# A change to a kernel

A Trainium2 kernel in raw Bass. Each change is traced through the code before it is run; then its result is given, and at the end why.

## The inputs

From the reference program:

~~~python
D_MODEL = 1024
BATCH = 1
SEQ = 512
DEPTH = 1
CHUNK = 64
CONV_CH = 512
CONV_WIDTH = 31
N_HEADS = 8
HEAD_DIM = 64
N_KV = 2
ATTN_W = N_HEADS * HEAD_DIM
IDX_HEADS = 8
IDX_DIM = 32
TOPK_MAX = 256
Q_BLOCK = 128
REL_BUCKETS = 32
REL_MAX_DIST = 128
N_GROUPS = 4
EXPERTS_PER_GROUP = 8
N_EXPERTS = N_GROUPS * EXPERTS_PER_GROUP
EXPERT_FF = 256
TOP_IN_GROUP = 2
EPS = 1e-6
SPLITS = (2 * CONV_CH, ATTN_W, N_KV * HEAD_DIM, N_KV * HEAD_DIM,
          IDX_HEADS * IDX_DIM, IDX_DIM, IDX_HEADS, D_MODEL, D_MODEL)
IN_COLS = 2 * CONV_CH + ATTN_W + 2 * N_KV * HEAD_DIM + IDX_HEADS * IDX_DIM + IDX_DIM + IDX_HEADS + 2 * D_MODEL
kernel_name = "hybrid_conv_dsa_hmoe_block"
_drawn_inputs = setup_inputs
def setup_inputs(seed: int = 0) -> dict:
    key = jax.random.key(seed)
    ks = jax.random.split(key, 24)
    nrm = lambda k, shape, scale: jax.random.normal(k, shape, jnp.float32) * scale
    D = D_MODEL
    return {
        "x": nrm(ks[0], (BATCH, SEQ, D), 1.0),
        "g_mix": 1.0 + nrm(ks[1], (DEPTH, D), 0.01),
        "w_in": nrm(ks[2], (DEPTH, D, IN_COLS), D ** -0.5),
        "conv_w": nrm(ks[3], (DEPTH, CONV_WIDTH, CONV_CH), CONV_WIDTH ** -0.5),
        "conv_b": nrm(ks[4], (DEPTH, CONV_CH), 0.01),
        "conv_ln_g": 1.0 + nrm(ks[5], (DEPTH, CONV_CH), 0.01),
        "conv_ln_b": nrm(ks[6], (DEPTH, CONV_CH), 0.01),
        "w_conv_out": nrm(ks[7], (DEPTH, CONV_CH, D), CONV_CH ** -0.5),
        "w_attn_out": nrm(ks[8], (DEPTH, ATTN_W, D), ATTN_W ** -0.5),
        "w_out": nrm(ks[9], (DEPTH, D, D), D ** -0.5),
        "rel_bias": nrm(ks[10], (REL_BUCKETS, N_HEADS), 0.5),
        "g_ffn": 1.0 + nrm(ks[11], (DEPTH, D), 0.01),
        "w_group_router": nrm(ks[12], (DEPTH, D, N_GROUPS), D ** -0.5),
        "b_group_router": nrm(ks[13], (DEPTH, N_GROUPS), 0.01),
        "w_expert_router": nrm(ks[14], (DEPTH, N_GROUPS, D, EXPERTS_PER_GROUP), D ** -0.5),
        "b_expert_router": nrm(ks[15], (DEPTH, N_GROUPS, EXPERTS_PER_GROUP), 0.01),
        "w_e_gate": nrm(ks[16], (DEPTH, N_EXPERTS, D, EXPERT_FF), D ** -0.5),
        "w_e_up": nrm(ks[17], (DEPTH, N_EXPERTS, D, EXPERT_FF), D ** -0.5),
        "w_e_down": nrm(ks[18], (DEPTH, N_EXPERTS, EXPERT_FF, D), EXPERT_FF ** -0.5),
        "g_final": 1.0 + nrm(ks[19], (D,), 0.01),
    }
def setup_inputs(seed=0):
    import zlib
    import numpy as np
    out = dict(_drawn_inputs(seed))
    spreads = {}
    factors = {'conv_ln_g': 16.42,
     'conv_ln_b': 15.753,
     'b_group_router': 23.119,
     'b_expert_router': 15.564,
     'g_final': 32.144,
     'g_mix': 3.13,
     'conv_b': 2.685,
     'g_ffn': 5.189}
    for name, (base, spread) in spreads.items():
        noise = np.random.default_rng([zlib.crc32(name.encode()), seed]).standard_normal(out[name].shape)
        drawn = base * np.exp(spread * noise) if base else spread * noise
        out[name] = __import__('jax').numpy.asarray(drawn.astype(out[name].dtype))
    for name, factor in factors.items():
        out[name] = (out[name] * factor).astype(out[name].dtype)
    return out
~~~

## The kernel

This version passes the check below. Parts that the changes do not touch are left out, as marked.

~~~python
from contextlib import ExitStack
import numpy as np
import concourse.bass as bass
from concourse import mybir
F32 = mybir.dt.float32
BF16 = mybir.dt.bfloat16
F32R = mybir.dt.float32r
I32 = mybir.dt.int32
U32 = mybir.dt.uint32
ALU = mybir.AluOpType
ACT = mybir.ActivationFunctionType
AX = mybir.AxisListType.X
P = 128
BANK = 512
NEG = -3.0e38
MASKED = -1.0e30
EPS = 1e-6
CHUNK = 64
HEAD_DIM = 64
TOPK = 128
BIG_ROW = 4096
BUCKET_STARTS = [0, 1, 2, 3, 4, 5, 6, 7, 8, 12, 16, 23, 32, 46, 64, 91]
def bucket_runs(lowest, highest):
    ends = [s - 1 for s in BUCKET_STARTS[1:]] + [1 << 20]
    runs = []
    for k in range(15, -1, -1):
        runs.append((-ends[k], -max(BUCKET_STARTS[k], 1), 16 + k))
    for k in range(16):
# ... lines 29 to 34 stand in the diff
    return ap.unsqueeze(axis).to_broadcast(shape)
def build(nc, x, g_mix, w_in, conv_w, conv_b, conv_ln_g, conv_ln_b, w_conv_out, w_attn_out, w_out,
          rel_bias, g_ffn, w_gr, b_gr, w_er, b_er, w_e_gate, w_e_up, w_e_down, g_final, out):
    _, T, D = x.shape
    TB = T // P
    KD = D // P
    C = conv_w.shape[2]
    CC = C // P
    TAPS = conv_w.shape[1]
    PAD = TAPS - 1
    H = rel_bias.shape[1]
    NG, EG = w_er.shape[1], w_er.shape[3]
    NE = NG * EG
    FF = w_e_gate.shape[3]
# ... lines 49 to 54 stand in the diff
    LW = NG + NE
    QI0 = 2 * C + H * HEAD_DIM + 2 * P
    KI0 = QI0 + IH * ID
    GATE0 = KI0 + ID + IH
    NSMALL = ID + IH
    h2_dram = nc.dram_tensor("h2_rows", (T, D), F32).ap()
# ... lines 61 to 67 stand in the diff
        def sem(name):
            return ctx.enter_context(nc.semaphore(name))
        bank = [ctx.enter_context(nc.psum_tensor(f"bank{i}", [P, BANK], F32)) for i in range(8)]
        REG = 2 * 3 * 2048
        r0 = sb("region0", [P, REG])
        r0_at = nc.sbuf_base - 4 * REG
        r1 = sb("region1", [P, REG])
        r1_at = nc.sbuf_base - 4 * REG
        region = [r0, r1]
        win = [r0[:, s * 2048:(s + 1) * 2048].rearrange("p (k n) -> p k n", k=KD) for s in range(2)]
        relu = r0[:, 4096:8192].rearrange("p (u n) -> p u n", u=8)
        prob = [r0[:, 4096 + s * 2048:6144 + s * 2048].rearrange("p (r n) -> p r n", r=4) for s in range(2)]
        wao = r0[:, 0:4096].rearrange("p (k n) -> p k n", k=CC)
        wco = r0[:, 8192:12288].rearrange("p (k n) -> p k n", k=CC)
# ... lines 82 to 89 stand in the diff
        gA, gB = gates[:, 0:KD, :], gates[:, KD:2 * KD, :]
        h2row = gates[:, 0:KD, :].rearrange("p k n -> p (k n)").rearrange("p (b n) -> p b n", b=TB)
        def part(name, shape, at_):
            return nc.alloc_sbuf_tensor_at(name, shape, F32R, offset=at_).ap()
# ... lines 94 to 97 left out
        ki_part = part("ki_part", [P, 2, T], gates_at + 4 * 2048)
        o_part = part("o_part", [P, 2, CC, T], r0_at + 4 * 4096)
        s_part = part("s_part", [P, 2, CC, T], r1_at + 4 * 4096)
# ... lines 101 to 134 stand in the diff
        part1 = sb("part1", [P, 1])
        blkcode = sb("blkcode", [P, 2 * TB])
        half_tiles = sb("half_tiles", [P, NE])
        rev = sb("rev", [P, EG])
        mhalf = sb("mhalf", [P, 1])
        cvrow = gflat[0:TAPS + 3, 5504:5504 + C]
# ... lines 141 to 147 stand in the diff
        rs = sb("rs", [P, 3, TB])
        m8 = sb("m8", [P, 8])
# ... lines 150 to 157 left out
        gluf = glu[:, :, :].rearrange("p c n -> p (c n)")
        cut = [0]
# ... lines 160 to 176 left out
        tab = sb("tab", [P, PAIRS + 1], I32)
        posc = sb("posc", [P, 2 * TB])
        hic = sb("hic", [P, 2 * TB])
        posi = sb("posi", [P, 2 * TB], I32)
# ... lines 181 to 190 stand in the diff
        toki = sb("toki", [P, MAXT], I32)
        sidx = sb("sidx", [P, MAXT], U32)
        gidx = sb("gidx", [P, MAXT + RING + 1], U32)
# ... lines 194 to 197 left out
        ld_x = [sem(f"ld_x{b}") for b in range(TB)]
        ld_rows = sem("ld_rows")
        ld_gmix = sem("ld_gmix")
        ld_relb = sem("ld_relb")
        ld_win = [sem("ld_win0"), sem("ld_win1")]
        ld_small = sem("ld_small")
        ld_wco = sem("ld_wco")
        ld_wao = sem("ld_wao")
        ld_wout = [sem("ld_wout0"), sem("ld_wout1")]
        ld_router = sem("ld_router")
        ld_gbc = sem("ld_gbc")
# ... lines 209 to 216 stand in the diff
        st_out = sem("st_out")
# ... lines 218 to 224 stand in the diff
            ys_free rows_ready xg_ready sidx_copy""".split()
        S = {n: sem(n) for n in names}
# ... lines 227 to 230 left out
        NPROJ = 1 + 2 * len(pair_col)
        AO0, CO0, WO0 = NPROJ, NPROJ + KD, NPROJ + 2 * KD
        WO1 = WO0 + KD // 2
        NUNIT = WO0 + KD
        FREE0 = 21
# ... lines 236 to 253 left out
        def pair_at(s):
            return (s % NG) * (EG // 2) + s // NG
        attn = [(b, g) for b in range(TB) for g in range(2)]
        tiles_before = [sum(b2 + 1 for b2, _ in attn[:i]) for i in range(len(attn) + 1)]
        units_a, units_b, nxt = [], [], FREE0
# ... lines 259 to 270 left out
        def _(sp):
            for b in range(TB):
                sp.dma_start(xr[:, b, :], x[0, b * P:(b + 1) * P, :]).then_inc(ld_x[b], 16)
            sp.dma_start(wsm, w_in2[:, :, KI0:GATE0]).then_inc(ld_small, 16)
            for p in range(len(pair_col)):
# ... lines 276 to 278 left out
                if p == 1:
                    sp.dma_start(cvrow[0:TAPS, :], conv_w[0]).then_inc(ld_rows, 16)
                    for i, w in enumerate((conv_b, conv_ln_g, conv_ln_b)):
                        sp.dma_start(cvrow[TAPS + i:TAPS + i + 1, :], w).then_inc(ld_rows, 16)
                    with nc.allow_non_contiguous_dma(reason="32 x 8 values"):
                        sp.dma_start(relbT[:], rel_bias.rearrange("k h -> h k")).then_inc(ld_relb, 16)
                    sp.dma_start(wr_g[:], w_gr[0].rearrange("(p k) g -> p k g", k=KD)).then_inc(ld_router, 16)
                    sp.dma_start(wr_e[:], w_er[0].rearrange("g (p k) e -> p g (k e)", k=KD)).then_inc(ld_router, 16)
                    sp.dma_start(br[:, 0:NG], b_gr.to_broadcast([P, NG])).then_inc(ld_router, 16)
                    sp.dma_start(br[:, NG:LW], b_er.rearrange("a g e -> a (g e)").to_broadcast([P, NE]))\
# ... lines 289 to 299 stand in the diff
            sp.wait_ge(S["unit_mm"], NPROJ)
            sp.dma_start(wco, w_conv_out[0].rearrange("(k p) n -> p k n", p=P)).then_inc(ld_wco, 16)
            wo_in = w_out[0].rearrange("(k p) n -> p k n", p=P)
            for hf, before_ in ((0, CO0), (1, WO0)):
# ... lines 304 to 312 stand in the diff
                    sp.dma_start(w_gu[slot][:, e, m, half, :, :],
                                 w[0, pair * 2 + e, rows, :].rearrange("(p k) f -> p k f", k=KD // 2))\
                        .then_inc(ld_gu[slot], 16)
            def load_half(slot, pair, half):
                for e in range(2):
                    load_expert(slot, pair, e, half)
            def load_down(slot, pair):
                for e in range(2):
                    sp.dma_start(w_dn[slot][:, e, :, :],
                                 w_e_down[0, pair * 2 + e].rearrange("(j p) n -> p j n", j=2))\
                        .then_inc(ld_dn[slot], 16)
            sp.wait_ge(S["w_lo"], NUNIT)
# ... lines 325 to 330 left out
            for b in range(TB):
                sp.wait_ge(S["h2_ready"], b + 1)
                sp.dma_start(h2_dram[b * P:(b + 1) * P, :], h2row[:, b, :]).then_inc(st_h2, 16)
# ... lines 334 to 343 stand in the diff
                load_half(slot, pair, 1)
# ... lines 345 to 356 stand in the diff
            for b in range(TB):
# ... lines 358 to 360 left out
                sp.dma_start(out[0, b * P:(b + 1) * P, :], xr[:, b, :]).then_inc(st_out, 16)
            sp.wait_ge(st_out, 16 * TB)
        @block.gpsimd
        def _(pool):
            g = nc.gpsimd
            done = [0]
            def link(ins):
                done[0] += 1
                ins.then_inc(S["pool_chain"], 1)
                pool.wait_ge(S["pool_chain"], done[0])
# ... lines 371 to 373 left out
            link(g.memset(ident[:], 0.0))
            link(g.affine_select(out=ident[:], in_=ident[:], compare_op=ALU.not_equal, fill=1.0, base=0,
                                 pattern=[[-1, P]], channel_multiplier=1))
# ... lines 377 to 383 stand in the diff
                pool.wait_ge(S["var_ready"], b + 1)
                g.tensor_tensor(rs[:, 0, b:b + 1], ss[:, 0, b:b + 1], mhalf[:], ALU.pow)\
# ... lines 386 to 392 left out
            g.iota(half_tiles[:], pattern=[[0, PAIRS], [MAXT, 2]], base=0, channel_multiplier=0,
                   allow_small_or_imprecise_dtypes=True)
            link(g.memset(part_half[:], 0.0))
# ... lines 396 to 431 stand in the diff
                g.tensor_tensor(rs[:, 1, b:b + 1], ss[:, 1, b:b + 1], mhalf[:], ALU.pow)\
                    .then_inc(S["rstd_ready"], 1)
            pool.wait_ge(st_h2, 16 * TB)
            pool.wait_ge(S["x2_mm"], 2 * TB)
# ... lines 436 to 442 left out
            tiles = pool.value_load(tab[0:1, PAIRS:PAIRS + 1], min_val=PAIRS, max_val=MAXT - 1)
# ... lines 444 to 462 left out
            with pool.Fori(0, MAXT // RING) as i:
                for q in range(RING):
                    t = RING * i + q
                    with pool.If(t < tiles):
# ... lines 467 to 480 left out
                        g.tensor_copy(si1[:, q:q + 1], sidx[:, bass.ds(t, 1)]).then_inc(S["sidx_copy"], 1)
                        pool.wait_ge(S["sidx_copy"], t + 1)
                        pool.wait_ge(S["yev_a"], t + 2)
# ... lines 484 to 488 left out
            for b in range(TB):
                pool.wait_ge(S["var_ready"], 2 * TB + b + 1)
# ... lines 491 to 498 stand in the diff
            mm = nc.tensor.matmul
            tr = nc.tensor.transpose
            pe.wait_ge(S["consts_ready"], 1)
# ... lines 502 to 519 left out
            def products(out_, a_parts, b_parts, start, stop):
                turns = ((0, 0), (0, 1), (1, 0))
# ... lines 522 to 535 left out
            def index_products(group):
                b, hb = 1 + group // 2, group % 2
                n = P * (b + 1)
                for i in range(4):
                    turn = 4 * group + i
# ... lines 541 to 562 left out
            for b in range(TB):
                last = tr(bank[6][:, b * P:(b + 1) * P], vT[:, b * P:(b + 1) * P], ident[:])
            last.then_inc(S["vt_mm"], 1)
            for group, units in ((2, (6,)), (3, (7, 8)), (4, (9,)), (5, range(10, FREE0 - 2))):
# ... lines 567 to 591 stand in the diff
                    if s >= 2:
                        pe.wait_ge(S["pt_ev"], tiles_before[i] + s - 1)
# ... lines 594 to 596 left out
                    last.then_inc(S["pt_mm"], 1)
                pe.wait_ge(S["pt_ev"], tiles_before[i + 1])
                if i:
                    pe.wait_ge(S["ot_ev"], i)
                for s in range(b + 1):
                    for par in range(2):
                        lo = HEAD_DIM * par
# ... lines 604 to 606 left out
                last.then_inc(S["pv_mm"], 1)
# ... lines 608 to 620 left out
            def branch_out(u, parts):
                pe.wait_ge(S["w_lo"], u + 1)
                turn = u - AO0
# ... lines 624 to 672 left out
            mm(bank[3][:, 0:NE], ones_b[:], Mtot, start=True, stop=True).then_inc(S["rank_mm"], 1)
# ... lines 674 to 680 left out
            def transpose_tile(t):
                pe.wait_ge(S["xg_ready"], t + 1)
                view = xg.rearrange("p (q k) -> p k q", k=KD // 2)
                for k in range(KD // 2):
                    last = tr(bank[6 + k // 2][:, k % 2 * P:(k % 2 + 1) * P], view[:, k, :], ident[:])
                    if k % 2:
# ... lines 687 to 727 stand in the diff
            act.dma_start(gmix, g_mix.to_broadcast([P, D])).then_inc(ld_gmix, 16)
# ... lines 729 to 771 left out
            def step(u):
                split_hi(u + 2)
                unit_out(u)
            def index_relu(group):
                n = P * (2 + group // 2)
                for i in range(4):
                    turn = 4 * group + i
# ... lines 779 to 798 left out
            a(wi[:, :, :].rearrange("p b h -> p (b h)"), bank[7][:, 0:TB * IH], ACT.Copy,
              scale=float(ID * IH) ** -0.5).then_inc(S["vt_ev"], 1)
# ... lines 801 to 831 left out
                    act.wait_ge(S["pt_mm"], tiles_before[i] + s + 1)
# ... lines 833 to 856 left out
            for c in range(CC):
                act.wait_ge(S["z_ready"], c + 1)
                a(sT[:, c, :], yv[:, c, :], ACT.Silu, scale=cv[:, c, TAPS + 1:TAPS + 2],
                  bias=cv[:, c, TAPS + 2:TAPS + 3]).then_inc(S["silu_ready"], 1)
# ... lines 861 to 897 left out
            tiles = act.value_load(tab[0:1, PAIRS:PAIRS + 1], min_val=PAIRS, max_val=MAXT - 1)
# ... lines 899 to 916 left out
        def _(dve):
            v = nc.vector
            done = [0]
            def link(ins):
                done[0] += 1
                ins.then_inc(S["dve_chain"], 1)
                dve.wait_ge(S["dve_chain"], done[0])
# ... lines 924 to 928 left out
            def h_low(n):
                dve.wait_ge(S["hhi_ready"], n + 1)
                b, kh = n // 2, n % 2
                at_ = (slice(None), slice(4 * kh, 4 * kh + 4), slice(b * P, (b + 1) * P))
                v.tensor_tensor(h_lo[at_], bank[4 + n % 4][:].rearrange("p (k n) -> p k n", k=4),
                                h_hi[at_].bitcast(F32), ALU.subtract).then_inc(S["hlo_ready"], 1)
# ... lines 935 to 945 left out
                h_low(n)
# ... lines 947 to 953 stand in the diff
                last = v.tensor_tensor(ki_part[32 * i:32 * i + 32, 1, :], bank[0][0:ID, :],
# ... lines 955 to 961 left out
            for b in range(1, TB):
                n = P * (b + 1)
                for h in range(IH):
                    turn = (b - 1) * IH + h
                    dve.wait_ge(S["ix_relu"], turn + 1)
# ... lines 967 to 973 left out
                    dve.wait_ge(S["ix_acc"], turn + 1)
                link(v.memset(index_score[0:CHUNK, n - CHUNK:n], NEG))
                src = index_score
                for _ in range(TOPK // 8):
                    link(v.max(m8[:], src[:, 0:n]))
# ... lines 979 to 985 stand in the diff
                v.tensor_tensor(glu[:, c, PAD:PAD + T], glu[:, c, PAD:PAD + T], sig[:, c, :], ALU.mult)\
                    .then_inc(S["glu_done"], 1)
            dve.wait_ge(S["glu_done"], CC)
            dve.wait_ge(S["cv_ev"], 1)
# ... lines 990 to 1021 stand in the diff
            def outputs_out(i):
                b, gr = attn[i]
# ... lines 1024 to 1033 stand in the diff
                    logits_out(i + 1)
                if i:
                    outputs_out(i - 1)
            dve.wait_ge(S["conv_step"], CC * TAPS)
# ... lines 1038 to 1043 left out
            for c in range(CC):
                dve.wait_ge(S["o_hi"], c + 1)
                v.tensor_tensor(o_part[:, 1, c, :], oT[:, c, :], o_part[:, 0, c, :].bitcast(F32), ALU.subtract)\
                    .then_inc(S["o_lo"], 1)
            def attn_branch(n):
                dve.wait_ge(S["gate_ready"], 1 + n // 4)
                dve.wait_ge(S["unit_mm"], AO0 + n + 1)
                v.tensor_tensor(gB[:, n, :], gB[:, n, :], bank[2 + (AO0 + n) % 4][:], ALU.mult)\
                    .then_inc(S["branch_ev"], 1)
# ... lines 1053 to 1074 left out
            for n in range(KD):
                dve.wait_ge(S["gate_ready"], 3 + n // 4)
                dve.wait_ge(S["unit_mm"], CO0 + n + 1)
                v.tensor_tensor(gA[:, n, :], gA[:, n, :], bank[2 + (CO0 + n) % 4][:], ALU.mult)\
                    .then_inc(S["branch_ev"], 1)
                dve.wait_ge(S["branch_ev"], KD + n + 1)
                v.tensor_tensor(gA[:, n, :], gA[:, n, :], gB[:, n, :], ALU.add).then_inc(S["merged"], 1)
# ... lines 1082 to 1084 left out
            dve.wait_ge(ld_router, 64)
            v.tensor_copy(wr[:, :, 0:NG], wr_g[:])
# ... lines 1087 to 1093 stand in the diff
            dve.wait_ge(S["unit_mm"], WO0 + 4)
            for b in range(TB):
                residual(0, b)
            for b in range(TB):
                dve.wait_ge(S["wo_mm"], b + 1)
# ... lines 1099 to 1105 stand in the diff
                                 spread(br[:], 1, TB), ALU.add))
            dve.wait_ge(S["consts_ready"], 2)
# ... lines 1108 to 1187 left out
            tiles = dve.value_load(tab[0:1, PAIRS:PAIRS + 1], min_val=PAIRS, max_val=MAXT - 1)
            dve.wait_ge(S["rows_ready"], 1)
            v.tensor_copy(xg, ring[:, 0, :]).then_inc(S["xg_ready"], 1)
            rows_T(0)
            with dve.Fori(0, tiles) as t:
                dve.wait_ge(S["rows_ready"], t + 2)
                v.tensor_copy(xg, ring[:, (t + 1) % RING, :]).then_inc(S["xg_ready"], 1)
                dve.wait_ge(S["silu_g"], t + 1)
                dve.wait_ge(S["hidT_mm"], t + 1)
                v.tensor_tensor(hid, sil, bank[0][:, P:2 * P], ALU.mult).then_inc(S["hid_ready"], 1)
                rows_T(t + 1)
                dve.wait_ge(S["hidT_mm"], t + 2)
                v.tensor_copy(hidT, bank[1][:, 0:P]).then_inc(S["hidT_ev"], 1)
            for b in range(TB + 1):
                if b < TB:
                    dve.wait_ge(ld_y[b], 32)
                    for c in range(2):
                        if b and c:
                            mean_square(2, b - 1)
                        v.scalar_tensor_tensor(xr[:, b, :], yrow[:, 2 * ((b + 2) % TB) + c, :], wts[:, c, b:b + 1],
                                               xr[:, b, :], ALU.mult, ALU.add).then_inc(S["y_add"], 1)
                        dve.wait_ge(S["y_add"], 2 * b + c + 1)
# ... lines 1210 to 1218 stand in the diff
        "w_e_gate", "w_e_up", "w_e_down", "g_final"]
def kernel(**inputs):
# ... lines 1221 to 1233 left out
~~~

## The check

Each version is built for the chip and then run in the instruction-level simulator with its race detector on. The run must end, and the outputs must be finite and agree with the reference within bounds. A version can fail by a data race, a semaphore race, a deadlock, NaN or inf, wrong values, a read of memory that it has not written, or a refusal by the build. The simulator fills memory that was never written with NaN and refuses most reads of bytes that still belong to an earlier tile. The race detector takes semaphore waits and drains, with what follows from them, as order. Queue order serves between TensorE's matmuls and transposes, except in the row-tile case below; on another engine it does not order a compute instruction's write after an earlier compute instruction's read, whatever the distance. It also counts as data races, when nothing orders them, two engines on one PSUM bank and 32-partition quadrant, reads included; two matmuls from different row tiles of one tiling mode into one bank and quadrant; and two Pool instructions in which different Q7 cores both read or both write the same 16 partitions, the cores being counted from each operand's start partition. A wait on an engine's compute instruction covers its earlier compute instructions. Most reads of SBUF or PSUM bytes last written under another tensor's name are refused, padding included.

## Change 1, to the kernel above

~~~diff
--- before.py
+++ after.py
@@ -29,6 +29,9 @@
         runs.append((BUCKET_STARTS[k], ends[k], k))
     clipped = [(max(a, lowest), min(b, highest), k) for a, b, k in runs]
     return [(a, b, k) for a, b, k in clipped if a <= b]
+def descending(ap):
+    (part, (step, n)) = ap.ap
+    return bass.AP(ap.tensor, ap.offset + step * (n - 1), [part, [-step, n]])
 def spread(ap, axis, n):
     shape = list(ap.shape)
     shape.insert(axis, n)
@@ -49,6 +52,7 @@
     SLOTS = 32
     PAIRS = NE // 2
     RING = 4
+    SETS = 3
     MAXT = 48
     assert PAIRS + (2 * T - PAIRS) // SLOTS < MAXT
     IH, ID = 8, 32
@@ -61,7 +65,7 @@
     y_dram = nc.dram_tensor("expert_rows", (2 * T, D), F32).ap()
     h2_halves = h2_dram.rearrange("t (u n) -> (t u) n", u=2)
     y_halves = y_dram.rearrange("t (u n) -> (t u) n", u=2)
-    bias_dram = nc.dram_tensor("bias_by_distance", (H, P, 640), F32).ap()
+    bias_dram = nc.dram_tensor("bias_by_distance", (H, 640), F32).ap()
     with ExitStack() as ctx:
         def sb(name, shape, dt=F32):
             return ctx.enter_context(nc.sbuf_tensor(name, shape, dt))
@@ -82,8 +86,6 @@
         wout = [r0[:, o:o + 4096].rearrange("p (k n) -> p k n", k=KD) for o in (0, 8192)]
         hrow = r1[:, 0:4096].rearrange("p (b n) -> p b n", b=TB)
         bias = r1[:, 0:4096].rearrange("p (h n) -> p h n", h=H)
-        w_gu = [r[:, 0:8192].rearrange("p (e m u k f) -> p e m u k f", e=2, m=2, u=2, k=KD // 2) for r in region]
-        w_dn = [r[:, 8192:12288].rearrange("p (e j n) -> p e j n", e=2, j=2) for r in region]
         xr = sb("x_rows", [P, TB, D])
         gates = sb("gates", [P, 2 * KD, T])
         gates_at = nc.sbuf_base - 4 * 2 * KD * T
@@ -101,34 +103,40 @@
         m_hi = part("m_hi", [P, KD, T], gates_at + 4 * 4096)
         m_lo = part("m_lo", [P, KD, T], r1_at)
         gflat = gates[:, :, :].rearrange("p k n -> p (k n)")
-        xg = gflat[:, 0:BANK]
-        xTs = gflat[:, 1024:1024 + BANK].rearrange("p (k n) -> p k n", k=KD // 2)
-        hid = gflat[:, 2048:2048 + P]
-        sil = gflat[:, 2304:2304 + P]
-        hidT = gflat[:, 2560:2560 + P]
-        ring = gflat[:, 4096:4096 + RING * BANK].rearrange("p (u n) -> p u n", u=RING)
-        yrow = gflat.rearrange("p (u n) -> p u n", u=8)
+        yrow = r1[:, 0:8192].rearrange("p (u n) -> p u n", u=8)
         conv_buf = sb("conv_buf", [P, 2 * CC, T])
         yv, sT = conv_buf[:, 0:CC, :], conv_buf[:, CC:2 * CC, :]
         h2T = conv_buf
-        ys = conv_buf[:, 0:RING, :]
+        w_gu = [r[:, 0:8192].rearrange("p (e m u k f) -> p e m u k f", e=2, m=2, u=2, k=KD // 2)
+                for r in (r0, r1, gflat)]
+        w_dn = [r.rearrange("p (e j n) -> p e j n", e=2, j=2)
+                for r in (r0[:, 8192:12288], r1[:, 8192:12288], conv_buf[:, :, :].rearrange("p k n -> p (k n)"))]
         pT = sT.rearrange("p s (r n) -> p s r n", r=4)
         sig = yv
         index_score = sT[:, 0, :]
         qT = sb("qT", [P, CC, T])
         oT = qT[:, :, :]
-        g_bc = qT[:, :, :].rearrange("p k n -> p (k n)").rearrange("p (u n) -> p u n", u=2)
+        ys = qT
+        g_ffn_bc = qT[:, 0:2, :].rearrange("p k n -> p (k n)")
+        g_final_bc = r1[:, 8192:8192 + D]
         kT = sb("kT", [P, 2, T])
         vrow = sb("v_rows", [P, TB, P])
         glu = sb("glu", [P, CC, PAD + T])
         bm = sb("bm", [P, 4, T])
         score, work = bm[:, 2, :], bm[:, 3, :]
+        ring = bm
+        xg = vrow[:, :, :].rearrange("p b n -> p (b n)")
+        kTf = kT[:, :, :].rearrange("p g n -> p (g n)")
+        xTs = kTf[:, 0:BANK].rearrange("p (k n) -> p k n", k=KD // 2)
         vT, wiT = bm[:, 1, :], bm[0:IH, 0, :]
-        mask = sb("mask", [P, 1280])
+        mask = sb("mask", [P, 912])
+        mask_b = sb("mask_b", [P, 1280], BF16)
         MOFF = [0, 128, 384, 768]
+        hid, sil, hidT = [mask_b[:, 2 * P * u:2 * P * (u + 1)].bitcast(F32) for u in range(3)]
         ident = sb("ident", [P, P])
         ones = sb("ones", [P, P])
         ones_b = sb("ones_b", [P, P], BF16)
+        ident_b = sb("ident_b", [P, P], BF16)
         before = sb("before", [P, P], BF16)
         iota = sb("iota", [P, 2 * MAXT])
         part_half = sb("part_half", [P, 1])
@@ -141,7 +149,7 @@
         cv = sb("cv", [P, CC, TAPS + 3])
         gmix = gflat[:, 4096:5120]
         relbT = sb("relbT", [H, 32])
-        gdist = sb("gdist", [H, 640])
+        gdist = mask[0:H, 0:640]
         wsm = gflat[:, 5120:5120 + KD * NSMALL].rearrange("p (k n) -> p k n", k=KD)
         wi = sb("wi", [P, TB, IH])
         ss = sb("ss", [P, 3, TB])
@@ -181,10 +189,9 @@
         loi = sb("loi", [P, 2 * TB], I32)
         segi = sb("segi", [P, 2 * TB], I32)
         hi = sb("hi", [P, 2 * TB])
-        bmf = bm[:, :, :].rearrange("p u n -> p (u n)")
-        ohhi = bmf[:, 0:768].rearrange("p (c n) -> p c n", c=2 * TB)
+        ohhi = gluf[:, cut[0] - 768:cut[0]].rearrange("p (c n) -> p c n", c=2 * TB)
         ohlo = mask[:, 0:128].bitcast(BF16).rearrange("p (c n) -> p c n", c=2 * TB)
-        ohv = bmf[:, 768:1536].bitcast(BF16).rearrange("p (c u n) -> p c u n", c=2 * TB, u=2)
+        ohv = kTf[:, 0:768].bitcast(BF16).rearrange("p (c u n) -> p c u n", c=2 * TB, u=2)
         inv = sb("inv", [P, MAXT])
         dst = sb("dst", [P, MAXT])
         dsti = sb("dsti", [P, MAXT], I32)
@@ -209,8 +216,8 @@
         st_bias = sem("st_bias")
         ld_bias = sem("ld_bias")
         st_h2 = sem("st_h2")
-        ld_gu = [sem("ld_gu0"), sem("ld_gu1")]
-        ld_dn = [sem("ld_dn0"), sem("ld_dn1")]
+        ld_gu = [sem(f"ld_gu{i}") for i in range(SETS)]
+        ld_dn = [sem(f"ld_dn{i}") for i in range(SETS)]
         gathered = [sem(f"gathered{u}") for u in range(RING)]
         scattered = [sem(f"scattered{u}") for u in range(RING)]
         ld_y = [sem(f"ld_y{b}") for b in range(TB)]
@@ -218,7 +225,7 @@
         names = """consts_ready ss_done var_ready rstd_ready h_ready cv_mm cv_ev xt_mm hhi_ready hlo_ready
             g_ready w_hi w_lo unit_mm unit_ev index_lo glu_done conv_step vt_mm vt_ev ix_mm ix_relu ix_acc
             mask_ready conv_ready ln_mm yc_ready sq_ready lnvar_ready lnstd_ready z_ready silu_ready s_hi s_lo
-            bm_ready qk_mm lg_done nm_ready ex_done ri_ready p_ready pt_mm pt_ev pv_mm ot_ev o_hi o_lo gate_ready branch_ev
+            qk_mm lg_done nm_ready ex_done ri_ready p_ready pt_mm pt_ev pv_mm ot_ev o_hi o_lo gate_ready branch_ev
             merged m_hi m_lo wo_mm wo_ev h2_ready x2_mm x2_ev wr_ready
             rt_mm exp_in exp_out m_ready rank_mm oh_ready tab_mm tab_ready gu_half gu_mm silu_g hid_ready
             hidT_mm hidT_ev y_mm yev_a xg_mm xtev_a xtev_v idx_copy y_add o_scaled o_half o_ready dve_chain pool_chain
@@ -289,11 +296,11 @@
                         .then_inc(ld_router, 16)
                 if p == 3:
                     sp.wait_ge(S["g_ready"], 1)
-                    sp.dma_start(bias_dram, spread(gdist[:], 1, P)).then_inc(st_bias, 16)
+                    sp.dma_start(bias_dram, gdist).then_inc(st_bias, 16)
                 if p == 5:
                     sp.wait_ge(st_bias, 16)
                     sp.wait_ge(S["xt_mm"], 2 * TB)
-                    sp.dma_start(bias, bass.AP(bias_dram.tensor, P - 1, [[640 - 1, P], [P * 640, H], [1, T]]))\
+                    sp.dma_start(bias, bass.AP(bias_dram.tensor, 0, [[1, P], [640, H], [1, T]]))\
                         .then_inc(ld_bias, 16)
             sp.wait_ge(S["w_lo"], NPROJ)
             sp.dma_start(wao, w_attn_out[0].rearrange("(k p) n -> p k n", p=P)).then_inc(ld_wao, 16)
@@ -304,9 +311,7 @@
                 sp.wait_ge(S["w_lo"], before_)
                 sp.dma_start(wout[hf], wo_in[:, :, hf * BANK:(hf + 1) * BANK]).then_inc(ld_wout[hf], 16)
             sp.wait_ge(S["o_lo"], CC)
-            sp.dma_start(g_bc[:, 0, :], g_ffn.to_broadcast([P, D])).then_inc(ld_gbc, 16)
-            sp.dma_start(g_bc[:, 1, :], g_final.rearrange("(a n) -> a n", a=1).to_broadcast([P, D]))\
-                .then_inc(ld_gbc, 16)
+            sp.dma_start(g_ffn_bc, g_ffn.to_broadcast([P, D])).then_inc(ld_gbc, 16)
             def load_expert(slot, pair, e, half):
                 rows = slice(half * (D // 2), (half + 1) * (D // 2))
                 for m, w in enumerate((w_e_gate, w_e_up)):
@@ -334,10 +339,16 @@
             for half in range(2):
                 load_half(1, pair_at(1), half)
             load_down(1, pair_at(1))
+            sp.wait_ge(st_h2, 16 * TB)
+            sp.wait_ge(S["x2_mm"], 2 * TB)
+            for half in range(2):
+                load_half(2, pair_at(2), half)
+            sp.wait_ge(S["rt_mm"], 1)
+            load_down(2, pair_at(2))
             sp.wait_ge(S["tab_ready"], 1)
-            for n in range(2, PAIRS):
-                slot, pair = n % 2, pair_at(n)
-                used = sp.value_load(tab[0:1, n - 1:n], min_val=1, max_val=MAXT)
+            for n in range(SETS, PAIRS):
+                slot, pair = n % SETS, pair_at(n)
+                used = sp.value_load(tab[0:1, n - SETS + 1:n - SETS + 2], min_val=1, max_val=MAXT)
                 sp.wait_ge(S["gu_half"], used)
                 load_half(slot, pair, 0)
                 sp.wait_ge(S["gu_mm"], used)
@@ -345,12 +356,11 @@
                 sp.wait_ge(S["y_mm"], used)
                 load_down(slot, pair)
             tiles = sp.value_load(tab[0:1, PAIRS:PAIRS + 1], min_val=PAIRS, max_val=MAXT - 1)
+            sp.wait_ge(S["y_mm"], sp.value_load(tab[0:1, PAIRS - 2:PAIRS - 1], min_val=1, max_val=MAXT))
+            sp.dma_start(g_final_bc, g_final.rearrange("(a n) -> a n", a=1).to_broadcast([P, D])).then_inc(ld_gbc, 16)
             for n in range(RING):
                 sp.wait_ge(scattered[n], ((tiles + (RING - 1 - n)) // RING) * 16)
             for b in range(TB):
-                if b == 2:
-                    sp.wait_ge(S["xtev_a"], tiles + 1)
-                    sp.wait_ge(S["xtev_v"], tiles + 1)
                 for c in range(2):
                     sp.dma_start(yrow[:, 2 * ((b + 2) % TB) + c, :], y_dram[c * T + b * P:c * T + (b + 1) * P, :])\
                         .then_inc(ld_y[b], 16)
@@ -377,7 +387,8 @@
             g.memset(ones[:], 1.0)
             for c in range(CC):
                 g.memset(glu[:, c, 0:PAD], 0.0)
-            g.memset(gdist[:], 0.0)
+            g.memset(gdist, 0.0)
+            g.memset(bm[:, 0, :], 0.0)
             g.memset(ones_b[:], 1.0).then_inc(S["consts_ready"], 1)
             pool.wait_ge(S["consts_ready"], 1)
             for b in range(TB):
@@ -396,36 +407,14 @@
             for c in (1, 3):
                 link(g.memset(part_half[32 * c:32 * c + 32, :], 1.0))
             g.iota(rev[:], pattern=[[-1, EG]], base=EG, channel_multiplier=0, allow_small_or_imprecise_dtypes=True)
-            link(g.memset(mask[:, 0:P], 0.0))
-            g.memset(mask[0:CHUNK, CHUNK:P], MASKED).then_inc(S["consts_ready"], 1)
+            g.tensor_copy(ident_b[:], ident[:])
+            link(g.memset(mask_b[:, 0:P], 0.0))
+            g.memset(mask_b[0:CHUNK, CHUNK:P], MASKED).then_inc(S["consts_ready"], 1)
             def split_lo(u):
                 pool.wait_ge(S["w_hi"], u + 1)
                 g.tensor_tensor(unit_part(u, 1), unit_raw(u), unit_part(u, 0).bitcast(F32), ALU.subtract)\
                     .then_inc(S["w_lo"], 1)
-            def bias_mask(i):
-                b, gr = attn[i]
-                n = P * (b + 1)
-                if i == 0:
-                    pool.wait_ge(ld_bias, 16)
-                    pool.wait_ge(S["consts_ready"], 2)
-                    pool.wait_ge(S["mask_ready"], TB - 1)
-                else:
-                    pool.wait_ge(S["lg_done"], 4 * i)
-                for r in range(4):
-                    g.tensor_tensor(bm[:, r, 0:n], bias[:, 4 * gr + r, T - n:T], mask[:, MOFF[b]:MOFF[b] + n],
-                                    ALU.add).then_inc(S["bm_ready"], 1)
-            for u in range(FREE0):
-                split_lo(u)
-            bias_mask(0)
-            split_lo(FREE0)
-            split_lo(FREE0 + 1)
-            for i in range(len(attn)):
-                if i + 1 < len(attn):
-                    bias_mask(i + 1)
-                split_lo(units_a[i] + 2)
-                if units_b[i]:
-                    split_lo(units_b[i] + 2)
-            for u in range(NPROJ + 2, NUNIT):
+            for u in range(NUNIT):
                 split_lo(u)
             for b in range(TB):
                 pool.wait_ge(S["var_ready"], TB + b + 1)
@@ -491,8 +480,9 @@
                 g.tensor_tensor(rs[:, 2, b:b + 1], ss[:, 2, b:b + 1], mhalf[:], ALU.pow)\
                     .then_inc(S["rstd_ready"], 1)
                 if b:
+                    pool.wait_ge(ld_gbc, 32)
                     pool.wait_ge(S["o_scaled"], b)
-                    g.tensor_tensor(xr[:, b - 1, BANK:D], xr[:, b - 1, BANK:D], g_bc[:, 1, BANK:D], ALU.mult)\
+                    g.tensor_tensor(xr[:, b - 1, BANK:D], xr[:, b - 1, BANK:D], g_final_bc[:, BANK:D], ALU.mult)\
                         .then_inc(S["o_half"], 1)
         @block.tensor
         def _(pe):
@@ -567,25 +557,36 @@
                 index_products(group)
                 for u in units:
                     project(u)
-            def logits(i):
+            def logits(i, heads):
                 b, gr = attn[i]
                 n = P * (b + 1)
-                for r in range(4):
+                if i == 0:
+                    pe.wait_ge(S["consts_ready"], 2)
+                elif b:
+                    pe.wait_ge(S["mask_ready"], b)
+                for r in heads:
+                    if r == 0 and i:
+                        pe.wait_ge(S["lg_done"], 4 * i)
+                    if r == 3:
+                        pe.wait_ge(S["lg_done"], 4 * i + 1)
+                    mm(bank[2 + r % 3][:, 0:n], ident_b[:], mask_b[:, MOFF[b]:MOFF[b] + n], start=True, stop=False)
+                for r in heads:
                     h = 4 * gr + r
                     lo = HEAD_DIM * (h % 2)
-                    if i:
-                        pe.wait_ge(S["lg_done"], 4 * (i - 1) + r + 1)
-                    mm(bank[2 + r][:, 0:n], qT[lo:lo + HEAD_DIM, h // 2, b * P:(b + 1) * P],
-                       kT[lo:lo + HEAD_DIM, gr, 0:n], start=True, stop=True).then_inc(S["qk_mm"], 1)
+                    mm(bank[2 + r % 3][:, 0:n], qT[lo:lo + HEAD_DIM, h // 2, b * P:(b + 1) * P],
+                       kT[lo:lo + HEAD_DIM, gr, 0:n], start=False, stop=True).then_inc(S["qk_mm"], 1)
             pe.wait_ge(S["ix_relu"], 24)
             pe.wait_ge(S["vt_ev"], 2)
-            logits(0)
+            logits(0, (0, 1, 2))
             project(FREE0 - 2)
+            logits(0, (3,))
             project(FREE0 - 1)
             for i, (b, gr) in enumerate(attn):
                 if i + 1 < len(attn):
-                    logits(i + 1)
+                    logits(i + 1, (0, 1, 2))
                 project(units_a[i])
+                if i + 1 < len(attn):
+                    logits(i + 1, (3,))
                 pe.wait_ge(S["unit_ev"], units_a[i])
                 pe.wait_ge(S["p_ready"], i + 1)
                 for s in range(b + 1):
@@ -687,41 +688,47 @@
                         last.then_inc(S["xg_mm"], 1)
             pe.wait_ge(S["x2_ev"], 2 * TB)
             transpose_tile(0)
-            with pe.Fori(0, PAIRS // 2) as i:
-                for slot in range(2):
-                    first = pe.value_load(tab[0:1, bass.ds(2 * i + slot, 1)], min_val=0, max_val=MAXT - 1)
-                    end = pe.value_load(tab[0:1, bass.ds(2 * i + (slot + 1), 1)], min_val=1, max_val=MAXT - 1)
-                    with pe.Fori(first, end) as t:
-                        pe.wait_ge(ld_gu[slot], 128 * i + 128)
-                        pe.wait_ge(S["xtev_a"], t + 1)
-                        pe.wait_ge(S["xtev_v"], t + 1)
-                        pe.wait_ge(S["hid_ready"], t + 1)
-                        for half in range(2):
-                            for k in range(KD // 2):
-                                for c in range(4):
-                                    e, j = divmod(c, 2)
-                                    at_ = 64 * e + 32 * half
-                                    last = mm(bank[0][32 * c:32 * c + 32, 0:FF], xTs[:, k, at_:at_ + 32],
-                                              w_gu[slot][:, e, :, half, k, j * P:(j + 1) * P],
-                                              start=(half == 0 and k == 0), stop=(half == 1 and k == KD // 2 - 1))
-                            if half == 0:
-                                last.then_inc(S["gu_half"], 1)
-                        last.then_inc(S["gu_mm"], 1)
-                        transpose_tile(t + 1)
-                        pe.wait_ge(S["hid_ready"], t + 2)
-                        pe.wait_ge(S["hidT_ev"], t + 1)
-                        tr(bank[1][:, 0:P], hid, ident[:]).then_inc(S["hidT_mm"], 1)
-                        pe.wait_ge(S["hidT_ev"], t + 2)
-                        pe.wait_ge(S["yev_a"], t + 1)
-                        pe.wait_ge(ld_dn[slot], 32 * i + 32)
-                        for j in range(2):
+            def pair_tiles(n, slot, turn):
+                first = pe.value_load(tab[0:1, n:n + 1] if isinstance(n, int) else tab[0:1, bass.ds(n, 1)],
+                                      min_val=0, max_val=MAXT - 1)
+                end = pe.value_load(tab[0:1, n + 1:n + 2] if isinstance(n, int) else tab[0:1, bass.ds(n + 1, 1)],
+                                    min_val=1, max_val=MAXT - 1)
+                with pe.Fori(first, end) as t:
+                    pe.wait_ge(ld_gu[slot], 128 * turn + 128)
+                    pe.wait_ge(S["xtev_a"], t + 1)
+                    pe.wait_ge(S["xtev_v"], t + 1)
+                    pe.wait_ge(S["hid_ready"], t + 1)
+                    for half in range(2):
+                        for k in range(KD // 2):
                             for c in range(4):
-                                e, n = divmod(c, 2)
-                                at_ = 64 * e + 32 * j
-                                last = mm(bank[2][32 * c:32 * c + 32, :], hidT[:, at_:at_ + 32],
-                                          w_dn[slot][:, e, j, n * BANK:(n + 1) * BANK],
-                                          start=(j == 0), stop=(j == 1))
-                        last.then_inc(S["y_mm"], 1)
+                                e, j = divmod(c, 2)
+                                at_ = 64 * e + 32 * half
+                                last = mm(bank[0][32 * c:32 * c + 32, 0:FF], xTs[:, k, at_:at_ + 32],
+                                          w_gu[slot][:, e, :, half, k, j * P:(j + 1) * P],
+                                          start=(half == 0 and k == 0), stop=(half == 1 and k == KD // 2 - 1))
+                        if half == 0:
+                            last.then_inc(S["gu_half"], 1)
+                    last.then_inc(S["gu_mm"], 1)
+                    transpose_tile(t + 1)
+                    pe.wait_ge(S["hid_ready"], t + 2)
+                    pe.wait_ge(S["hidT_ev"], t + 1)
+                    tr(bank[1][:, 0:P], hid, ident[:]).then_inc(S["hidT_mm"], 1)
+                    pe.wait_ge(S["hidT_ev"], t + 2)
+                    pe.wait_ge(S["yev_a"], t + 1)
+                    pe.wait_ge(ld_dn[slot], 32 * turn + 32)
+                    for j in range(2):
+                        for c in range(4):
+                            e, n = divmod(c, 2)
+                            at_ = 64 * e + 32 * j
+                            last = mm(bank[2][32 * c:32 * c + 32, :], hidT[:, at_:at_ + 32],
+                                      w_dn[slot][:, e, j, n * BANK:(n + 1) * BANK],
+                                      start=(j == 0), stop=(j == 1))
+                    last.then_inc(S["y_mm"], 1)
+            with pe.Fori(0, PAIRS // SETS) as i:
+                for slot in range(SETS):
+                    pair_tiles(SETS * i + slot, slot, i)
+            for n in range(PAIRS // SETS * SETS, PAIRS):
+                pair_tiles(n, n % SETS, n // SETS)
         @block.scalar
         def _(act):
             a = nc.scalar.activation
@@ -947,7 +954,7 @@
             dve.wait_ge(ld_relb, 16)
             dve.wait_ge(S["consts_ready"], 1)
             for lo, hi_, k in bucket_runs(-(P - 1), T - 1):
-                last = v.tensor_copy(gdist[:, T - 1 - hi_:T - lo], relbT[:, k:k + 1].to_broadcast([H, hi_ - lo + 1]))
+                last = v.tensor_copy(gdist[:, P - 1 + lo:P + hi_], relbT[:, k:k + 1].to_broadcast([H, hi_ - lo + 1]))
             last.then_inc(S["g_ready"], 1)
             dve.wait_ge(S["unit_ev"], 1)
             for i in range(4):
@@ -979,7 +986,7 @@
                     link(v.match_replace(work[:, 0:n], m8[:], src[:, 0:n], NEG))
                     src = work
                 link(v.tensor_tensor(work[:, 0:n], work[:, 0:n], index_score[:, 0:n], ALU.is_equal))
-                v.tensor_scalar(mask[:, MOFF[b]:MOFF[b] + n], work[:, 0:n], MASKED, None, ALU.mult)\
+                v.tensor_scalar(mask_b[:, MOFF[b]:MOFF[b] + n], work[:, 0:n], MASKED, None, ALU.mult)\
                     .then_inc(S["mask_ready"], 1)
             for c in range(CC):
                 dve.wait_ge(S["unit_ev"], 14 + c)
@@ -990,32 +997,44 @@
             TAPU = 3
             TURNS = (TAPS - 1) // TAPU
             turns_done = [0]
+            acc = bank[5]
+            def conv_tap(c, j, out_, count):
+                dve.wait_ge(S["conv_step"], count)
+                v.scalar_tensor_tensor(out_, glu[:, c, bass.ds(j, T)], cv[:, c, bass.ds(j, 1)], acc[:],
+                                       ALU.mult, ALU.add).then_inc(S["conv_step"], 1)
+            def conv_turns(c, first, turns):
+                if first == 0:
+                    if c:
+                        dve.wait_ge(S["conv_step"], c * TAPS)
+                    v.tensor_scalar(acc[:], glu[:, c, 0:T], cv[:, c, 0:1], cv[:, c, TAPS:TAPS + 1],
+                                    ALU.mult, ALU.add).then_inc(S["conv_step"], 1)
+                ends = first + turns == TURNS
+                if turns - ends:
+                    with dve.Fori(0, turns - ends) as i:
+                        for u in range(TAPU):
+                            conv_tap(c, i * TAPU + (first * TAPU + u + 1), acc[:],
+                                     i * TAPU + (c * TAPS + first * TAPU + u + 1))
+                if ends:
+                    for j in range(TAPS - TAPU, TAPS):
+                        conv_tap(c, j, acc[:] if j < TAPS - 1 else yv[:, c, :], c * TAPS + j)
             def conv_piece(turns):
-                pair, first = divmod(turns_done[0], TURNS)
-                turns_done[0] += turns
-                blocks = (2 * pair, 2 * pair + 1)
-                base = pair * 2 * TAPS
-                if first == 0:
-                    for c in blocks:
-                        v.tensor_scalar(yv[:, c, :], glu[:, c, 0:T], cv[:, c, 0:1], cv[:, c, TAPS:TAPS + 1],
-                                        ALU.mult, ALU.add).then_inc(S["conv_step"], 1)
-                with dve.Fori(0, turns) as i:
-                    for u in range(TAPU):
-                        for c in blocks:
-                            dve.wait_ge(S["conv_step"], i * (2 * TAPU)
-                                        + (base + first * 2 * TAPU + 2 * u + (c - blocks[0]) + 1))
-                            v.scalar_tensor_tensor(yv[:, c, :], glu[:, c, bass.ds(i * TAPU + (first * TAPU + u + 1), T)],
-                                                   cv[:, c, bass.ds(i * TAPU + (first * TAPU + u + 1), 1)],
-                                                   yv[:, c, :], ALU.mult, ALU.add).then_inc(S["conv_step"], 1)
+                while turns:
+                    c, first = divmod(turns_done[0], TURNS)
+                    now = min(turns, TURNS - first)
+                    conv_turns(c, first, now)
+                    turns_done[0] += now
+                    turns -= now
             def logits_out(i):
-                n = P * (attn[i][0] + 1)
+                b, gr = attn[i]
+                n = P * (b + 1)
+                if i == 0:
+                    dve.wait_ge(ld_bias, 16)
                 if i >= 2:
                     dve.wait_ge(S["pt_mm"], tiles_before[i - 1])
                 for r in range(4):
                     dve.wait_ge(S["qk_mm"], 4 * i + r + 1)
-                    dve.wait_ge(S["bm_ready"], 4 * i + r + 1)
-                    v.tensor_tensor_reduce(out=prob[i % 2][:, r, 0:n], in0=bank[2 + r][:, 0:n],
-                                           in1=bm[:, r, 0:n], scale=1.0, scalar=NEG, op0=ALU.add, op1=ALU.max,
+                    v.tensor_tensor_reduce(out=prob[i % 2][:, r, 0:n], in0=bank[2 + r % 3][:, 0:n],
+                                           in1=descending(bias[:, 4 * gr + r, 0:n]), scale=1.0, scalar=NEG, op0=ALU.add, op1=ALU.max,
                                            accum_out=mx[:, i % 2, r:r + 1]).then_inc(S["lg_done"], 1)
                 dve.wait_ge(S["lg_done"], 4 * i + 4)
                 v.tensor_scalar(nm[:, i % 2, :], mx[:, i % 2, :], -1.0, None, ALU.mult).then_inc(S["nm_ready"], 1)
@@ -1024,10 +1043,10 @@
                 dve.wait_ge(S["pv_mm"], i + 1)
                 v.tensor_copy(oT[:, 2 * gr:2 * gr + 2, b * P:(b + 1) * P],
                               bank[7][:, 0:2 * P].rearrange("p (j n) -> p j n", j=2)).then_inc(S["ot_ev"], 1)
-            conv_piece(3)
             logits_out(0)
+            conv_piece(6)
             for i, (b, gr) in enumerate(attn):
-                conv_piece(3 if i == 2 else 2)
+                conv_piece(6 if i == 2 else 4)
                 dve.wait_ge(S["ex_done"], i + 1)
                 v.reciprocal(ri[:, i % 2, :], sm[:, i % 2, :]).then_inc(S["ri_ready"], 1)
                 if i + 1 < len(attn):
@@ -1087,7 +1106,7 @@
             for gr in range(NG):
                 last = v.tensor_copy(wr[:, :, NG + gr * EG:NG + (gr + 1) * EG], wr_e[:, gr, :, :])
             last.then_inc(S["wr_ready"], 1)
-            dve.wait_ge(ld_gbc, 32)
+            dve.wait_ge(ld_gbc, 16)
             def residual(hf, b):
                 v.tensor_tensor(xr[:, b, hf * BANK:(hf + 1) * BANK], xr[:, b, hf * BANK:(hf + 1) * BANK],
                                 bank[wo_bank(hf, b)][:], ALU.add).then_inc(S["wo_ev"], 1)
@@ -1099,7 +1118,7 @@
                 residual(1, b)
                 mean_square(1, b)
                 dve.wait_ge(S["rstd_ready"], TB + b + 1)
-                v.scalar_tensor_tensor(h2row[:, b, :], xr[:, b, :], rs[:, 1, b:b + 1], g_bc[:, 0, :],
+                v.scalar_tensor_tensor(h2row[:, b, :], xr[:, b, :], rs[:, 1, b:b + 1], g_ffn_bc,
                                        ALU.mult, ALU.mult).then_inc(S["h2_ready"], 1)
             dve.wait_ge(S["rt_mm"], 1)
             link(v.tensor_tensor(lg, bank[1][:, 0:TB * LW].rearrange("p (b n) -> p b n", b=TB),
@@ -1210,9 +1229,11 @@
                 if b == TB:
                     mean_square(2, b - 1)
                 if b:
+                    if b == 1:
+                        dve.wait_ge(ld_gbc, 32)
                     dve.wait_ge(S["rstd_ready"], 2 * TB + b)
                     n = BANK if b < TB else D
-                    v.scalar_tensor_tensor(xr[:, b - 1, 0:n], xr[:, b - 1, 0:n], rs[:, 2, b - 1:b], g_bc[:, 1, 0:n],
+                    v.scalar_tensor_tensor(xr[:, b - 1, 0:n], xr[:, b - 1, 0:n], rs[:, 2, b - 1:b], g_final_bc[:, 0:n],
                                            ALU.mult, ALU.mult).then_inc(S["o_ready"], 1)
 _INS = ["x", "g_mix", "w_in", "conv_w", "conv_b", "conv_ln_g", "conv_ln_b", "w_conv_out", "w_attn_out", "w_out",
         "rel_bias", "g_ffn", "w_group_router", "b_group_router", "w_expert_router", "b_expert_router",
~~~

### Trace

1. The diff, in order.
 - `descending`: reversed free-dim AP. `SETS = 3`. `bias_dram` becomes (H, 640).
 - Views: `w_gu`/`w_dn` get a third set in `gflat` and `conv_buf`; `yrow` and `g_final_bc` in r1; `ys` and `g_ffn_bc` in qT; `ring` in bm; `xg` in vrow; `xTs` and `ohv` in kT; `hid/sil/hidT` in `mask_b`; `gdist`, `ohlo` in mask; `ohhi` in gluf.
 - New `mask_b`, `ident_b`; semaphores `ld_gu/ld_dn` times three, `bm_ready` gone.
 - SP: bias store and load, `ld_gbc` split, third set loaded, reload distance 3, `xtev` waits removed.
 - Pool: bm row 0 memset, bf16 constants, `bias_mask` removed. PE: mask matmul seeds the logits, banks 2 to 4, `pair_tiles`. DVE: conv accumulator in bank 5, reversed bias.

2. Space: `gdist` gave 2560 B and mask 1472 B; `mask_b` takes 2560 and `ident_b` 256. Net is minus 1216 B per partition. Semaphores: plus 2, minus 1.

3. Bias indexing. DVE writes `gdist[:, P - 1 + lo:P + hi_]`, so slot 127+d holds distance d; d from -127 to 511 fills slots 0 to 638, and the memset fills 639. The load gives bias[p,h,j] = dram[h, p+j], largest flat index 127+4480+511 = 5118 of 5120. The reversed read at key k takes j = n-1-k, slot p+n-1-k = 127 + (128b+p-k), the query-key distance. The values match, and a step of -1 along the free dim stays inside the row.

4. Life of `gdist` inside mask. Pool memsets precede `consts_ready` 1, which DVE awaits before writing; `g_ready` precedes the store; `st_bias` precedes the load. DVE's later `ohlo` write follows `dve.wait_ge(ld_bias, 16)`, hence the store's read. Closed.

5. Bias lifetime. Pool no longer reads it; DVE does, with `lg_done`. The overlaying `m_lo` comes after `merged`, a later DVE increment, so the reads are finished.

6. Mask constants. Are `ident_b` and `mask_b` written before PE reads? Both are before the second `consts_ready` increment on Pool, and `logits(0)` waits for 2. The chunk memset follows a linked memset. For b = 1, 2, 3 the wait is `mask_ready` b, matching MOFF 128, 384, 768 with lengths 256, 384, 512, total 1280. The value -1e30 survives bf16 as a huge negative and zeros stay zero.

7. PSUM groups. The mask matmul has start=True over columns 0:n; the head matmul has start=False on the same columns, so it adds, as the Trainium skill's accumulate flags say. Head 3 goes to bank 2 as head 0 did, from rows 64 to 127 instead of 0 to 63. Is that a row-tile clash? Before it PE waits `lg_done` 4i+1, which follows DVE's read of head 0, hence that matmul. The next block's head 0 waits `lg_done` 4i. Banks 3 and 4 are covered by the same wait. The mask matmul uses all 128 rows, so it is not another row tile of the same mode. Before block 0, `ix_relu` 24 covers the last index reads.

8. Deadlock over head 3? PE: heads 0-2 of i+1, `project(units_a[i])`, then head 3 waiting `lg_done` 4(i+1)+1. DVE reaches `logits_out(i+1)` after `ex_done` i+1, which ACT gives after `nm_ready` i+1 from `logits_out(i)`; that needs `qk_mm` 4i+4, already issued. For block 0, DVE's earlier waits reach `unit_ev` 17, while units through 18 are projected beforehand. The projection needs no later head. Pool's `split_lo` now waits only on `w_hi`. No cycle shows.

9. Convolution count. TURNS = 10. Pieces are 6, then 4,4,6,4,4,4,4,4: total 40 = 4 blocks. First: c=0, tap 0, then taps 1 to 18. Second: first=6, now=4, three looped turns give taps 19 to 27, then 28, 29, 30 with counts 28, 29, 30. Middle: at turns_done 28 the piece takes two turns of c=2 (one looped, one tail) and two of c=3. Last: 36 to 40 ends c=3 at step 124. Each tap waits for the count equal to c*31+j, so the accumulator's reads and writes are chained, and a new block waits c*31.

10. Is `acc` legal and is bank 5 free? Each instruction has one PSUM tensor input and fp32 output, which the Trainium skill's PSUM page allows VectorE. Conv starts after `qk_mm` 4, past `ix_relu` 24; logits no longer use bank 5. `branch_out` reuses banks 2 to 5, but needs `oT` complete; the last `outputs_out(7)` cannot be inside the loop, which ends at `outputs_out(6)`, and the `conv_step` wait follows that loop directly. So bank 5 is done by then. Projection banks are on left-out lines; the earlier code wrote bank 5 from PE at that same point.

11. Third weight set. `w_gu[2]` covers gates: h2row is read by the `st_h2` store and by transposes, and SP waits both `st_h2` 64 and `x2_mm` 8; `m_hi` was read by PE before those transposes. `w_dn[2]` covers `h2T`; SP waits `rt_mm` 1. `ys` has left conv_buf.

12. Reload and counts. For n=3, `used` = tab[1], the end of pair 0; for n=15, tab[13], the end of pair 12, slot 0. Each full load raises `ld_gu` by 8 DMAs, 128; PE waits 128*turn+128. The loop covers pairs 0 to 14 with turns 0 to 4; pair 15 is slot 0, turn 5, its sixth load. The reload follows `gu_half` of the slot's last tile, past every wait on the old count, so no partial sums mix. `n` is reassigned inside `pair_tiles` only after first and end are loaded.

13. Other overlays. `xTs` over `ohv`: PE's `xg_mm` follows its table matmuls, and evacuation waits on it. `xg` in vrow and `hid` in `mask_b` follow attention. `ys` over `g_ffn_bc` follows `h2_ready`. `ring` over bm: gathers wait for `st_h2` and `x2_mm`, long after `work` and `vT`; row 0, where only wiT's partitions were written, is memset first. `ohhi` overlays scratch whose allocation is left out; nothing printed contradicts it.

14. Tail. Slot 1 is last used by pair 13, whose end is tab[14]; SP waits `y_mm` for it before `g_final_bc` lands in `w_dn[1]`. `yrow` loads come after all scatters, so after every matmul. The removed `xtev` waits guarded views no longer under yrow. `ld_gbc`: DVE awaits 16 when only the first load exists; Pool and DVE await 32 before reading `g_final_bc`.

15. Weighing: the riskiest new access is head 3 reusing bank 2 from the other row tile, closed by `pe.wait_ge(S["lg_done"], 4 * i + 1)`; next is bank 5 as accumulator, closed by `conv_step` before the last output. The unseen scratch under `ohhi` is the remaining uncertainty. The forecast is a pass.

Verdict before the run: it passes the check (chance of passing: 80 in 100).

### Result

The version passed the check. It also gave the right result on a Trainium2 chip.

## Why change 1 passed

A near version produced NaN or inf:

~~~text
NonfiniteError: bm has 17408 nan elements, 26.5625%
~~~

From that version to this one:

~~~diff
--- before.py
+++ after.py
@@ -389,4 +389,5 @@
                 g.memset(glu[:, c, 0:PAD], 0.0)
             g.memset(gdist, 0.0)
+            g.memset(bm[:, 0, :], 0.0)
             g.memset(ones_b[:], 1.0).then_inc(S["consts_ready"], 1)
             pool.wait_ge(S["consts_ready"], 1)
~~~

The fragile place is `ring = bm`. The expert gathers now land in `bm`, whose row 0 earlier holds only `wiT = ... bm[0:IH, 0, :]`: 8 of 128 partitions. The change also removes `bias_mask`, which wrote `bm[:, r, 0:n]` on all partitions. `g.memset(bm[:, 0, :], 0.0)` gives every partition of slot 0 a value. It precedes the Pool instruction that raises `consts_ready`.

The near version lacks only that line. Its message counts 17408 NaN elements, 26.5625%, so the operand has 65536 elements: 128 partitions by 512, one ring slot. 17408 is 34 times 512, so 34 whole partitions were never filled. Likely these are 17 empty slots of a 32-slot expert tile, two half-rows each, which the gather skips. The gather is on left-out lines. The reader is likely `v.tensor_copy(xg, ring[:, 0, :])`; the message names only `bm`.

In the kernel before the change `ring` lay in `gflat`, over the gate buffers, which earlier work filled. Rows 1 to 3 of `bm` hold `vT`, `score` and `work`; no NaN was reported in them. The deciding rule, that the simulator fills never-written memory with NaN, comes from the check's statement, and the message shows it at work. On the chip this version gave the right result; no chip result is given for the near version.

The trace in hindsight. Step 13 decided it: "row 0, where only wiT's partitions were written, is memset first" names the line the near version lacks. It does not say why rows stay unwritten after a gather, and step 15 ranks bank 2 as the riskiest access instead.

Step 10 is false in "Each instruction has one PSUM tensor input": the opening `v.tensor_scalar(acc[:], glu[:, c, 0:T], ...)` has none; the taps have one. The skill page's limit of one still holds.

The recounts agree: minus 1216 B, flat index 5118, 40 turns, 124 steps, 128 per weight load.

Step 10 (projection banks) and step 13 (`ohhi` scratch) rested on left-out lines; the passing check settles those doubts for the simulator, and the chip result was right.

To carry over. When a gather buffer moves onto another tensor, check that every partition and column of each slot was written earlier, because rows the gather may skip keep what was there. A view such as `wiT` that covers 8 partitions does not initialise the row.
